# A change to a kernel

A Trainium2 kernel in Tile. Each change is traced through the code before it is run; then its result is given, and at the end why.

## The inputs

From the reference program:

~~~python
D_MODEL = 1024
BATCH = 1
SEQ = 1024
DEPTH = 2
N_HEADS = D_MODEL // 128
QK_NOPE_DIM = 64
QK_ROPE_DIM = 32
QK_HEAD_DIM = QK_NOPE_DIM + QK_ROPE_DIM
V_HEAD_DIM = 64
ATTN_WIDTH = N_HEADS * V_HEAD_DIM
Q_LORA_RANK = D_MODEL // 4
KV_LORA_RANK = D_MODEL // 4
ROPE_THETA = 10000.0
Q_BLOCK = 128
FOURIER_WIDTH = D_MODEL // 2
FOURIER_GROUP_DIM = 128
N_FOURIER_GROUPS = FOURIER_WIDTH // FOURIER_GROUP_DIM
N_BRANCHES = 2
NORM_EPS = 1e-6
IN_WIDTH = (Q_LORA_RANK + KV_LORA_RANK + QK_ROPE_DIM + ATTN_WIDTH
            + 2 * FOURIER_WIDTH + N_BRANCHES * D_MODEL)
kernel_name = "hybrid_mla_fourier_gated_encoder"
_drawn_inputs = setup_inputs
def setup_inputs(seed: int = 0) -> dict:
    key = jax.random.key(seed)
    ks = jax.random.split(key, 14)
    L, D = DEPTH, D_MODEL
    def nrm(k, shape, fan_in):
        return jax.random.normal(k, shape, jnp.float32) * fan_in ** -0.5
    def gain(k, shape):
        return 1.0 + 0.05 * jax.random.normal(k, shape, jnp.float32)
    return {
        "x": jax.random.normal(ks[0], (BATCH, SEQ, D), jnp.float32),
        "norm_g": gain(ks[1], (L, D)),
        "w_in": nrm(ks[2], (L, D, IN_WIDTH), D),
        "q_latent_g": gain(ks[3], (L, Q_LORA_RANK)),
        "kv_latent_g": gain(ks[4], (L, KV_LORA_RANK)),
        "w_uq": nrm(ks[5], (L, Q_LORA_RANK, N_HEADS * QK_HEAD_DIM), Q_LORA_RANK),
        "w_ukv": nrm(ks[6], (L, KV_LORA_RANK, N_HEADS * (QK_NOPE_DIM + V_HEAD_DIM)), KV_LORA_RANK),
        "q_head_g": gain(ks[7], (L, QK_HEAD_DIM)),
        "k_head_g": gain(ks[8], (L, QK_HEAD_DIM)),
        "w_attn_proj": nrm(ks[9], (L, ATTN_WIDTH, D), ATTN_WIDTH),
        "w_fourier_proj": nrm(ks[10], (L, FOURIER_WIDTH, D), FOURIER_WIDTH),
        "b_merge": 0.1 * jax.random.normal(ks[11], (L, N_BRANCHES, D), jnp.float32),
        "w_out": nrm(ks[12], (L, D, D), D) * (2 * DEPTH) ** -0.5,
    }
def setup_inputs(seed=0):
    import zlib
    import numpy as np
    out = dict(_drawn_inputs(seed))
    spreads = {}
    factors = {'norm_g': 4.523,
     'q_latent_g': 8.0,
     'kv_latent_g': 8.0,
     'w_uq': 3.629,
     'w_ukv': 3.277,
     'q_head_g': 8.0,
     'k_head_g': 8.0,
     'w_attn_proj': 3.274,
     'b_merge': 8.0}
    for name, (base, spread) in spreads.items():
        noise = np.random.default_rng([zlib.crc32(name.encode()), seed]).standard_normal(out[name].shape)
        drawn = base * np.exp(spread * noise) if base else spread * noise
        out[name] = __import__('jax').numpy.asarray(drawn.astype(out[name].dtype))
    for name, factor in factors.items():
        out[name] = (out[name] * factor).astype(out[name].dtype)
    return out
~~~

## The kernel

This version passes the check below. Parts that the changes do not touch are left out, as marked.

~~~python
from contextlib import ExitStack
import numpy as np
import concourse.bacc as bacc
import concourse.bass as bass
import concourse.tile as tile
from concourse import mybir
from concourse.bass_utils import run_bass_kernel_spmd
from concourse.masks import make_identity
F32 = mybir.dt.float32
F32R = mybir.dt.float32r
AF = mybir.ActivationFunctionType
ALU = mybir.AluOpType
AX = mybir.AxisListType
L, D, S, P = 2, 1024, 1024, 128
H, NOPE, ROPE, DK, DV = 8, 64, 32, 96, 64
KD = D // P
ST = S // P
NG = 4
EPS = 1e-6
CW = 544
KV = 2 * DV + ROPE
# ... lines 22 to 35 stand in the diff
    return ap.bitcast(F32)
class Trunk:
    def __init__(self, ctx, tc, io):
        self.tc, self.nc, self.io = tc, tc.nc, io
        nc = self.nc
# ... lines 41 to 47 stand in the diff
        d = lambda name, shape: self.dram.tile(shape, F32, name=name)
# ... lines 49 to 54 stand in the diff
        self.kv_d = d("kv_d", [P, ST, H, KV])
        self.filler = None
        self.first = {}
        c = self.const
        self.rb = c.tile([P, S], F32, name="rb")
        make_identity(nc, self.rb[:, 0:P])
        self.identr = c.tile([P, P], F32R, name="identr")
        nc.vector.tensor_copy(self.identr, self.rb[:, 0:P])
        self.ident = f(self.identr)
        self.ones = c.tile([P, 1], F32, name="ones")
        nc.vector.memset(self.ones, 1.0)
        warm = c.tile([P, 1], F32, name="warm")
# ... lines 67 to 69 left out
        self.ng = c.tile([P, L, KD], F32, name="ng")
        nc.sync.dma_start(self.ng, io["norm_g"].rearrange("l p k -> p l k"))
        self.r = c.tile([P, ST], F32, name="r")
    def constants(self):
        nc, io, c = self.nc, self.io, self.const
# ... lines 75 to 78 left out
        self.bm = c.tile([P, L, 2, KD], F32, name="bm")
# ... lines 80 to 88 left out
        self.cs = c.tile([P, 2, ST, 16], F32, name="cs")
        nc.sync.dma_start(self.cs, io["rope"].rearrange("j p t d -> p j t d"))
    def psum(self, name, tr=1, fl=3):
        self.tr_n, self.fl_n, self.attn = tr, fl, tr == 2
        if self.ps_ctx is not None:
            self.ps_ctx.close()
        self.ps_ctx = ExitStack()
        self.ps = self.ps_ctx.enter_context(self.tc.tile_pool(name=name, bufs=2, space=bass.MemoryType.PSUM))
    def mm_ps(self, name):
        return self.ps.tile([P, 1024], F32, tag="mm", name=name)
    def tr_ps(self, name):
        return self.ps.tile([P, 512], F32, tag="tr", bufs=self.tr_n, name=name)
    def pv_ps(self, name):
        if not self.attn:
            return self.fl_ps(name)
        return self.ps.tile([P, 512], F32, tag="pv", bufs=1, name=name)
    def fl_ps(self, name):
        return self.ps.tile([P, 512], F32, tag="fl", bufs=self.fl_n, name=name)
    def stage(self, src, name):
        t = self.io_p.tile([P, S], F32, tag="st", name=name)
        if src is not None:
            self.nc.sync.dma_start(t, src)
        return t
    def split_pool(self, src, hi, lo):
        nc = self.nc
        nc.gpsimd.tensor_scalar(hi, src, 1.0, 1.0, op0=ALU.mult, op1=ALU.mult)
        nc.gpsimd.tensor_tensor(lo, src, f(hi), op=ALU.subtract)
    def split_fast(self, src, hi, lo):
# ... lines 117 to 138 stand in the diff
            nc.vector.tensor_tensor(lo[:, k:k + step, :], r, f(hi[:, k:k + step, :]), op=ALU.subtract)
        return hi, lo
    def mm3(self, out, pairs):
        n = len(pairs)
        for i, (ah, al, bh, bl) in enumerate(pairs):
            self.nc.tensor.matmul(out, ah, bh, start=(i == 0), stop=False)
# ... lines 145 to 158 stand in the diff
            nc.scalar.activation(hi, ps, AF.Copy)
            nc.vector.tensor_tensor(lo, ps, f(hi), op=ALU.subtract)
        else:
            nc.scalar.activation(hi, ps, AF.Copy, scale=scale)
            nc.vector.scalar_tensor_tensor(lo, ps, scale, f(hi), op0=ALU.mult, op1=ALU.subtract)
    def rstd(self, out, ss, n):
        nc = self.nc
        nc.vector.tensor_scalar(ss, ss, 1.0 / n, EPS, op0=ALU.mult, op1=ALU.add)
        w = 1
        for d in out.shape[1:]:
            w *= d
        nc.gpsimd.tensor_tensor(out, ss, self.mhalf[:, :w], op=ALU.pow)
    def fill(self, n=1):
        for _ in range(n):
            if self.filler is not None:
                next(self.filler, None)
    def feed(self, l, t, xt, pool, xg):
# ... lines 176 to 194 left out
    def bcast(self):
        nc = self.nc
        for c in range(2):
            tp = self.tr_ps(f"rb{c}")
# ... lines 199 to 202 left out
    def tables(self, pool):
# ... lines 204 to 206 left out
        nc.gpsimd.dma_start(t, self.io["tables"])
        alt = pool.tile([1, 1, 258], F32R, name="t_alt")
        nc.gpsimd.dma_start(alt[:, 0, :], self.io["alt"][0])
        out, at = {"alt": alt}, 0
        for n, c in w.items():
            out[n] = t[:, :, at:at + c]
            at += c
        return out
    def u_products(self, l, i, xg, feed=None):
        nc = self.nc
        if i == 0:
            ab, dc = self.mm_ps("ab"), self.mm_ps("dc")
# ... lines 219 to 225 stand in the diff
                k = 2 * kp + kk
                if feed:
# ... lines 228 to 244 stand in the diff
        mult, add, sub = ALU.mult, ALU.add, ALU.subtract
        for i in range(2):
            banks = self.first.pop("banks", None) or self.u_products(l, i, xg)
            if i == 1:
                self.bcast()
            t = lambda j, n: fp.tile([P, 512], F32, tag=f"h{j}", name=f"{n}{i}")
            r = [self.r[:, 2 * j + i:2 * j + i + 1] for j in range(4)]
            V = nc.vector
            a, b, e, e2 = t(0, "ua"), t(1, "ub"), t(2, "ue"), t(3, "ue2")
            nc.scalar.activation(a, banks[0], AF.Copy, scale=r[0])
            nc.scalar.activation(b, banks[1], AF.Copy, scale=r[1])
            V.scalar_tensor_tensor(e, banks[2], r[2], a, op0=mult, op1=add)
            V.scalar_tensor_tensor(a, banks[2], r[2], a, op0=mult, op1=sub)
            V.scalar_tensor_tensor(e2, banks[3], r[3], b, op0=mult, op1=add)
            V.scalar_tensor_tensor(b, banks[3], r[3], b, op0=mult, op1=sub)
# ... lines 260 to 271 left out
            for g in range(NG):
                hi, lo = [self.part(fold, g, j)[:, :, i, :] for j in range(2)]
# ... lines 274 to 278 left out
    def fourier(self, g, fold, T, pool, mid):
        nc = self.nc
        add, sub = ALU.add, ALU.subtract
        V = nc.vector
        fh, fl = [self.part(fold, g, j) for j in range(2)]
        def pos(out, kind, tab, extra=False):
# ... lines 285 to 288 left out
            for i in range(2):
                ah, al = fh[:, kind, i, :], fl[:, kind, i, :]
# ... lines 291 to 293 left out
        A = [pool.tile([P, 2, 2, P], F32R, tag=f"h{j}", name=f"A{j}_{g}") for j in range(2)]
        B = [pool.tile([P, 2, 2, P], F32R, tag=f"h{j + 2}", name=f"B{j}_{g}") for j in range(2)]
# ... lines 296 to 309 left out
    def channels(self, g, AB, T, pool, mid):
        nc = self.nc
        add, sub = ALU.add, ALU.subtract
        V = nc.vector
        A, B = AB
# ... lines 315 to 325 left out
        F = pool.tile([P, S], F32, tag="F", bufs=2, name=f"F{g}")
# ... lines 327 to 329 left out
    def gate(self, g, F, z, mid, gF):
        nc = self.nc
        V = nc.vector
        V.tensor_copy(mid[3][:, g, :], z[:, 512:1024:256])
        V.tensor_tensor(F, F, z, op=ALU.mult)
# ... lines 335 to 337 left out
    def middle(self, m_ps, pool, mid, gF):
        nc = self.nc
        V = nc.vector
# ... lines 341 to 343 left out
        V.tensor_tensor(G, G, mid[3], op=ALU.mult)
        for g in range(NG):
            hi, lo = [gF[g][:, j, 512:1024:256] for j in range(2)]
            nc.scalar.activation(hi, G[:, g], AF.Copy)
            V.tensor_tensor(lo, G[:, g], f(hi), op=ALU.subtract)
    def phase_a(self, l, xg, fp, gF):
        nc, io = self.nc, self.io
        mult = ALU.mult
        T = None
        fold = [self.slot(f"fold{g}") for g in range(NG)]
        mid = [fp.tile([P, NG], F32R, name=f"mid{j}") for j in range(2)]
        mid += [fp.tile([P, NG], F32, name="mid2"), fp.tile([P, NG, 2], F32, name="mid3")]
        def make_z(g):
            ps = self.fm(self.wtile(io["w_fm"][l, ZF0 + g], KD, f"wz{g}"), xg, KD, f"zf{g}")
            z = fp.tile([P, S], F32, tag="z", bufs=2, name=f"zs{g}")
            nc.vector.tensor_tensor(z, ps, self.rb, op=mult)
            s = self.stage(None, f"zsig{g}")
            nc.scalar.activation(s, z, AF.Sigmoid)
# ... lines 362 to 368 stand in the diff
                self.folded_u(l, xg, fp, fold)
            elif kind == "z":
                zs[g] = make_z(g)
            elif kind == "T":
                T = self.tables(fp)
            elif kind == "F":
                ABs[g] = self.fourier(g, fold, T, fp, mid)
            elif kind == "M":
                m_ps = self.fl_ps("m_ps")[:, 0:NG]
                ch = T["chan"]
                self.mm3(m_ps, [(ch[:, 0, 0:P], ch[:, 1, 0:P], mid[0], mid[1])])
            elif kind == "C":
                Fs[g] = self.channels(g, ABs.pop(g), T, fp, mid)
            elif kind == "f":
                self.fill(g)
# ... lines 384 to 426 stand in the diff
        pool = ctx.enter_context(self.tc.tile_pool(name=f"wc{l}{half}", bufs=1, side=self.os))
        self.w_c = self.wmat(pool, self.io["w_c"][l][:, :, a:a + n], [P, KD, n], 2, f"wc{half}")
        return ctx
    def latent(self, l, half, xg, w_pool, lat, cp, cb):
        tc, nc, io = self.tc, self.nc, self.io
        n = (256, 288)[half]
        ss = cp.tile([P, ST], F32, name=f"ssc{half}")
        rr = cp.tile([P, ST], F32, name=f"rrc{half}")
        wh, wl = self.w_c
        for t in range(ST):
            ts = slice(t * P, (t + 1) * P)
            ps = self.mm_ps(f"c{half}{t}")[:, :n]
            for k in range(KD):
                nc.tensor.matmul(ps, xg[0][:, k, ts], wh[:, k, :], start=(k == 0), stop=False)
# ... lines 441 to 452 left out
        for k in range(2):
            for c in range(2):
                tp = self.tr_ps(f"lt{half}{k}{c}")
                for j in range(4):
                    nc.tensor.transpose(tp[:, j * P:(j + 1) * P], cb[:, c * 4 + j, k * P:(k + 1) * P], self.ident)
                cs = slice(c * 512, c * 512 + 512)
# ... lines 459 to 462 left out
        mult = ALU.mult
# ... lines 464 to 471 left out
    def queries(self, l, lat, up):
        nc, io, rt = self.nc, self.io, self.rt
        mult, add = ALU.mult, ALU.add
        w = self.wmat(up, io["w_uq"][l], [P, 2, H * DK], 1, "wuq")
        for t in range(ST):
            ts = slice(t * P, (t + 1) * P)
# ... lines 478 to 483 left out
            Q = up.tile([P, 2, 4, DK], F32, tag="Q", bufs=2, name=f"Q{t}")
# ... lines 485 to 500 left out
    def keys(self, l, lat, up, kpe, ssk):
        nc, io = self.nc, self.io
        mult, add = ALU.mult, ALU.add
        w = self.wmat(up, io["w_ukv"][l], [P, 2, H * 128], 1, "wukv")
        for t in range(ST):
            ts = slice(t * P, (t + 1) * P)
# ... lines 507 to 512 left out
            R = up.tile([P, H, KV], F32, tag="KV", bufs=2, name=f"KV{t}")
# ... lines 514 to 520 left out
            self.rstd(ss[:, 1], ss[:, 0], DK)
            rk = ss[:, 1].unsqueeze(2)
            nc.vector.tensor_tensor(kn, kn, rk.broadcast_to([P, H, NOPE]), op=mult)
            nc.gpsimd.tensor_tensor(R[:, :, 128:KV], kpe[:, t, :].unsqueeze(1).broadcast_to([P, H, ROPE]), rk.broadcast_to([P, H, ROPE]), op=mult)
            nc.sync.dma_start(self.kv_d[:, t], R)
            self.fill(F_KV[t])
    def layer(self, l, xg, x_ctx, res_d, out_d):
        tc, nc, io = self.tc, self.nc, self.io
        sub, mult, add = ALU.subtract, ALU.mult, ALU.add
        self.xs, self.os = (("right", "left"), ("left", "right"))[l % 2]
        xs, os = self.xs, self.os
        g_ctx = ExitStack()
        gp = g_ctx.enter_context(tc.tile_pool(name=f"g{l}", bufs=1, side=os))
        self.slot = lambda name: gp.tile([P, 2, S], F32R, tag="slot", bufs=NG, name=f"{name}_{l}")
# ... lines 535 to 543 stand in the diff
            kpe = bp.tile([P, ST, ROPE], F32, name="kpe")
            ssk = bp.tile([P, ST], F32, name="ssk")
            for half in range(2):
                if half == 0:
                    self.fill(F_PRE[0])
                    wcp = self.load_c(l, 0)
                else:
                    self.fill(F_PRE[1])
                with tc.tile_pool(name=f"lat{l}{half}", bufs=1, side=xs) as lp:
                    lat = [lp.tile([P, 2, S], F32R, name=f"lat{half}{j}") for j in range(2)]
                    with tc.tile_pool(name=f"c{l}{half}", bufs=1, side=xs) as cp:
                        cb = cp.tile([P, ST, 288], F32, name=f"cb{half}")
                        self.latent(l, half, xg, wcp, lat, cp, cb)
                        if half == 0:
                            wcp = self.load_c(l, 1)
                        if half:
                            kp = cb[:, :, 256:288]
                            tmp = cp.tile([P, ST, ROPE], F32, name="ktmp")
                            nc.vector.tensor_tensor(tmp, kp, kp, op=mult)
                            nc.vector.tensor_reduce(ssk, tmp, axis=AX.X, op=add)
                            nc.vector.tensor_tensor(kpe, kp, rt[:, 2], op=mult)
                            nc.vector.tensor_tensor(tmp[:, :, 0:16], kp[:, :, 16:32], rt[:, 3, :, 0:16], op=mult)
                            nc.vector.tensor_tensor(tmp[:, :, 16:32], kp[:, :, 0:16], rt[:, 3, :, 16:32], op=mult)
                            nc.vector.tensor_tensor(kpe, kpe, tmp, op=add)
                    with tc.tile_pool(name=f"u{l}{half}", bufs=1, side=xs) as up:
                        if half == 0:
                            self.queries(l, lat, up)
                        else:
                            self.keys(l, lat, up, kpe, ssk)
# ... lines 573 to 597 stand in the diff
            self.split_pool(f(KVh)[:, :, 0:DV], V[:, :, 0:DV], V[:, :, DV:2 * DV])
            kT = [ap.tile([DK, S], F32R, tag=f"kT{j}", bufs=B_KT, name=f"kT{j}_{h}") for j in range(2)]
            for cc in range(2):
                cs = slice(cc * 512, cc * 512 + 512)
                tp = self.tr_ps(f"kt{h}{cc}")
# ... lines 603 to 617 stand in the diff
        t = c * 4 + j
        js = slice(j * P, (j + 1) * P)
        halves = []
        nm2 = ap.tile([P, 2], F32, tag="nm2", bufs=4, name=f"nm2{h}{t}")
        for kc in range(2):
            ks = slice(kc * 512, kc * 512 + 512)
            s_ps = self.ps.tile([P, 512], F32, tag="s", bufs=B_S, name=f"s{h}{t}{kc}")
            self.mm3(s_ps, [(qT[0][:, js], qT[1][:, js], kT[0][:, ks], kT[1][:, ks])])
            nc.vector.tensor_reduce(nm2[:, kc:kc + 1], s_ps, axis=AX.X, op=ALU.max)
            halves.append(s_ps)
        nm = ap.tile([P, 1], F32, tag="nm", bufs=4, name=f"nm{h}{t}")
        nc.vector.tensor_reduce(nm, nm2, axis=AX.X, op=ALU.max, negate=True)
# ... lines 630 to 637 left out
    def values(self, u, k, ap):
# ... lines 639 to 642 left out
        if k < ST:
            tp = self.tr_ps(f"pt{h}{c}{k}")
            for j in range(4):
                nc.tensor.transpose(tp[:, j * P:(j + 1) * P].bitcast(F32R), u["P"][j][k // 4][:, (k % 4) * P:(k % 4 + 1) * P], self.identr)
            pT = [ap.tile([P, 512], F32R, tag=f"pT{j}", bufs=B_PT, name=f"pT{j}_{h}{c}{k}") for j in range(2)]
        last = k == ST
        for kk, q, at in [x for x in u["due"] if last or x[2] <= k]:
            nc.tensor.matmul(u["o"], u["V"][:, kk, :], q[0], start=(u["n"] == 0), stop=False)
            u["n"] += 1
            nc.tensor.matmul(u["o"], u["V"][:, kk, :], q[1], start=False, stop=(u["n"] == ST))
        u["due"] = [x for x in u["due"] if not (last or x[2] <= k)]
        if k < ST:
            if k in POOL_K:
                pf = ap.tile([P, 512], F32, tag="pf", bufs=B_PF, name=f"pf{h}{c}{k}")
                nc.scalar.activation(pf, tp, AF.Copy)
                self.split_pool(pf, pT[0], pT[1])
                u["due"].append((k, pT, k + D2))
# ... lines 660 to 675 stand in the diff
                    if what == "S" and nxt:
                        self.scores(nxt, j, ap, sum_e)
# ... lines 678 to 685 stand in the diff
            if hh == 0 and c == 0:
                oU = ap.tile([P, S], F32, tag="oU", bufs=1, name=f"oU{hp}")
            o_ps = cur["o"]
            mine = slice(hh * DV, (hh + 1) * DV)
            rest = slice((1 - hh) * DV, (2 - hh) * DV)
            nc.scalar.activation(oU[mine, cs], o_ps[rest, :], AF.Copy)
            nc.vector.tensor_tensor(oU[mine, cs], o_ps[mine, :], oU[mine, cs], op=ALU.add)
            if hh and c:
                rinv = ap.tile([P, 2, ST], F32, tag="rinv", name=f"rinv{hp}")
                sv = sum_e[:, 2 * hp:2 * hp + 2]
                nc.vector.tensor_tensor(rinv, sv[:, :, :, 0], sv[:, :, :, 1], op=ALU.add)
                nc.vector.reciprocal(rinv, rinv)
                za = self.stage(self.za_d[hp], f"za{hp}")
                R = self.stage(None, f"R{hp}").rearrange("p (t j d) -> p t j d", t=ST, j=2)
                nc.gpsimd.tensor_scalar(R, rinv.rearrange("p j t -> p t j").unsqueeze(3).broadcast_to([P, ST, 2, DV]), 1.0, 1.0, op0=ALU.mult, op1=ALU.mult)
                for cc in range(2):
                    ccs = slice(cc * 512, cc * 512 + 512)
                    tp = self.tr_ps(f"rb{hp}{cc}")
                    for j in range(4):
                        nc.tensor.transpose(tp[:, j * P:(j + 1) * P], R[:, cc * 4 + j].rearrange("p j d -> p (j d)"), self.ident)
                    nc.vector.tensor_tensor(oU[:, ccs], tp, oU[:, ccs], op=ALU.mult)
                    nc.gpsimd.tensor_tensor(za[:, ccs], za[:, ccs], oU[:, ccs], op=ALU.mult)
                if hp < H // 2 - 1:
                    nc.sync.dma_start(self.og_d[hp], za)
            cur = nxt
        return za
# ... lines 712 to 721 stand in the diff
        with tc.tile_pool(name=f"og{l}", bufs=1, side=os) as op_:
            oG = [op_.tile([P, 4, S], F32R, name=f"oG{j}") for j in range(2)]
            mT = [mp.tile([P, KD, S], F32R, name=f"mT{j}") for j in range(2)]
            for t in range(4):
# ... lines 726 to 737 stand in the diff
                nc.vector.tensor_tensor(mT[1][:, t, :], sa, f(mT[0][:, t, :]), op=sub)
        last = l + 1 == L
        n_ctx = ExitStack()
        if not last:
            xp = n_ctx.enter_context(tc.tile_pool(name=f"x{l + 1}", bufs=1, side=os))
            xg = [xp.tile([P, KD, S], F32R, name=f"xg{l + 1}{j}") for j in range(2)]
# ... lines 744 to 750 stand in the diff
                    nc.sync.dma_start(dst[:, cs], xr[:, cs])
                if not last:
                    self.feed(l + 1, t, xr, op_, xg)
            if not last:
                self.norm(op_)
        m_ctx.close()
        return None if last else (xg, n_ctx)
    def run(self):
        tc, nc, io = self.tc, self.nc, self.io
# ... lines 760 to 772 stand in the diff
                t = p.tile([P, S], F32, tag="x", bufs=8, name=f"x{k}")
                nc.sync.dma_start(t, io["xT"][k])
                if k == 0:
                    load_wu(1)
                self.feed(0, k, t, p, xg)
            self.first["banks"] = self.u_products(0, 0, xg, feed)
            self.constants()
            self.norm(p)
        res = io["xT"]
        for l in range(L):
            og = self.layer(l, xg, x_ctx, res, io["out"])
            nxt = self.merge(l, og, x_ctx, res, io["out"])
            if nxt:
                xg, x_ctx = nxt
# ... lines 787 to 797 left out
def _pair(a):
    hi = _round12(a)
    return np.stack([hi, _round12(a - hi)]).astype(np.float32)
def _constants():
# ... lines 802 to 812 left out
    def rows(t):
# ... lines 814 to 821 left out
    half = ROPE // 2
# ... lines 823 to 848 left out
def kernel(**inputs):
# ... lines 850 to 853 left out
    io = {k: nc.dram_tensor(f"in_{k}", a.shape, mybir.dt.from_np(a.dtype), kind="ExternalInput").ap() for k, a in arrays.items()}
    io["out"] = nc.dram_tensor("out_0", (KD, P, S), F32, kind="ExternalOutput").ap()
# ... lines 856 to 861 left out
~~~

## The check

Each version is built for the chip and then run in the instruction-level simulator with its race detector on. The run must end, and the outputs must be finite and agree with the reference within bounds. A version can fail by a data race, a semaphore race, a deadlock, NaN or inf, wrong values, a read of memory that it has not written, or a refusal by the build. The simulator fills memory that was never written with NaN and refuses most reads of bytes that still belong to an earlier tile. Tile gives a tile its slot at its first write; tiles of one tag take their slots in the order in which the code first writes them, while other ready work may be reordered; a deadlock over slots is found when the kernel is built. The race detector takes semaphore waits and drains, with what follows from them, as order. Queue order serves between TensorE's matmuls and transposes, except in the row-tile case below; on another engine it does not order a compute instruction's write after an earlier compute instruction's read, whatever the distance. It also counts as data races, when nothing orders them, two engines on one PSUM bank and 32-partition quadrant, reads included; two matmuls from different row tiles of one tiling mode into one bank and quadrant; and two Pool instructions in which different Q7 cores both read or both write the same 16 partitions, the cores being counted from each operand's start partition. A wait on an engine's compute instruction covers its earlier compute instructions. Most reads of SBUF or PSUM bytes last written under another tensor's name are refused, padding included.

## Change 1, to the kernel above

~~~diff
--- before.py
+++ after.py
@@ -22,14 +22,15 @@
 POOL_K = (0, 2, 4)
 D1, D2 = 2, 4
 B_ST = 3
-F_PRE = (1, 2)
-F_C = (0, 1, 0, 1, 0, 0, 0, 1)
+F_PRE = (1, 1)
+F_C = (0, 1, 0, 0, 0, 1, 0, 0)
 F_LAT = (2, 2)
-F_Q = (0, 1, 0, 1, 0, 1, 1, 0)
-F_KV = (0, 0, 0, 2, 0, 3, 0, 0)
-F_ATT = (0, 0, 0, 0, 2, 0, 0, 0, 0, 0, 0, 0, 0, 0, 0, 1, 0, 1, 0, 0, 0, 1, 0, 0, 0, 1, 0, 0, 0, 1, 0, 0, 0, 1, 0, 0, 0, 0, 0, 0, 0, 1, 0, 0, 0, 1, 0, 0, 0, 1, 0, 0, 0, 0, 0, 0, 0, 1, 0, 0, 0, 0, 0, 1)
-B_P, B_E, B_PT, B_KT, B_PF, B_S = (6, 8), 4, 4, 2, 2, 3
-ORD = "SFVV"
+F_Q = (0, 1, 0, 1, 0, 1, 0, 1)
+F_KV = (0, 0, 0, 1, 0, 1, 0, 0)
+AHEAD, BEHIND = 3, 2
+B11, T2, B21, T3, T1, T4, B22 = range(7)
+B_P, B_E, B_PT, B_KT, B_PF, B_S = (8, 8), 6, 4, 2, 2, 5
+ORD = "SVV"
 SEQ = ('u z0 T F0 z1 C0 G0 F1 z2 C1 F2 G1 C2 F3 z3 M C3 G2 G3', 'u z0 T F0 z1 C0 G0 F1 z2 C1 F2 G1 C2 F3 z3 G2 M C3 G3')
 U0, ZF0, GA0, GF0 = 4, 8, 12, 20
 def f(ap):
@@ -41,7 +42,7 @@
         self.ps_ctx = None
         pool = lambda name, bufs, **k: ctx.enter_context(tc.tile_pool(name=name, bufs=bufs, **k))
         self.const = pool("const", 1, side="left")
-        self.wp = pool("wp", 2, side="left")
+        self.wp = pool("wp", 1, side="left")
         self.io_p = pool("stage", B_ST, side="left")
         self.psum("p0")
         self.dram = pool("spill", 1, space=bass.MemoryType.DRAM)
@@ -49,6 +50,7 @@
         self.x1_d = d("x1_d", [KD, P, S])
         self.mf_d = d("mf_d", [KD, P, S])
         self.ga_d = d("ga_d", [KD, P, S])
+        self.gf_d = d("gf_d", [KD, P, S])
         self.za_d = d("za_d", [H // 2, P, S])
         self.og_d = d("og_d", [H // 2, P, S])
         self.q_d = d("q_d", [P, ST, H, DK])
@@ -117,22 +119,26 @@
         nc = self.nc
         nc.scalar.activation(hi, src, AF.Copy)
         nc.vector.tensor_tensor(lo, src, f(hi), op=ALU.subtract)
-    def wtile(self, src, K, name, rows=None):
-        nc = self.nc
-        raw = self.wp.tile([P, 1024], F32, tag="raw", name=f"{name}_r")
-        hi = self.wp.tile([P, 1024], F32R, tag="hi", name=f"{name}_h")
-        lo = self.wp.tile([P, 1024], F32R, tag="lo", name=f"{name}_l")
-        n = K * P
-        nc.sync.dma_start(raw[:, :n], src)
-        self.split_pool(raw[:, :n], hi[:, :n], lo[:, :n])
-        v = lambda t: t[:, :n].rearrange("p (k m) -> p k m", k=rows or K)
-        return v(hi), v(lo)
+    def raw(self, src, n, name):
+        t = self.wp.tile([P, 1024], F32, tag="raw", bufs=3, name=name)
+        self.nc.sync.dma_start(t[:, :n], src)
+        return t
+    def op_tiles(self, name):
+        return [self.wp.tile([P, 512], F32R, tag=t, bufs=4, name=f"{name}_{t}") for t in ("hi", "lo")]
+    def wtile(self, src, n, name, width=P):
+        raw = self.raw(src, n * width, f"{name}_r")
+        out = []
+        for j in range(0, n * width, 512):
+            hi, lo = self.op_tiles(f"{name}{j}")
+            self.split_pool(raw[:, j:j + 512], hi, lo)
+            out += [(hi[:, k:k + width], lo[:, k:k + width]) for k in range(0, 512, width)]
+        return out
     def wmat(self, pool, src, shape, step, name):
         nc = self.nc
         hi = pool.tile(shape, F32R, name=f"{name}_h")
         lo = pool.tile(shape, F32R, name=f"{name}_l")
         for k in range(0, shape[1], step):
-            raw = self.wp.tile([P, 1024], F32, tag="raw", name=f"{name}_r{k}")
+            raw = self.wp.tile([P, 1024], F32, tag="raw", bufs=3, name=f"{name}_r{k}")
             r = raw[:, :step * shape[2]].rearrange("p (k m) -> p k m", k=step)
             nc.sync.dma_start(r, src[:, k:k + step, :])
             nc.scalar.activation(hi[:, k:k + step, :], r, AF.Copy)
@@ -145,14 +151,21 @@
             self.nc.tensor.matmul(out, ah, bl, start=False, stop=False)
             self.nc.tensor.matmul(out, al, bh, start=False, stop=(i == n - 1))
     def fmc(self, ps, w, rhs, K, c):
-        (wh, wl), (rh, rl) = w, rhs
         cs = slice(c * 512, c * 512 + 512)
-        self.mm3(ps, [(wh[:, k, :], wl[:, k, :], rh[:, k, cs], rl[:, k, cs]) for k in range(K)])
+        self.mm3(ps, [(*w[k], rhs[0][:, k, cs], rhs[1][:, k, cs]) for k in range(K)])
     def fm(self, w, rhs, K, name):
         ps = self.mm_ps(name)
         for c in range(2):
             self.fmc(ps[:, c * 512:c * 512 + 512], w, rhs, K, c)
         return ps
+    def fm_part(self, ps, w, rhs, ks, K):
+        for c in range(2):
+            cs = slice(c * 512, c * 512 + 512)
+            for k in ks:
+                wh, wl = w[k]
+                self.nc.tensor.matmul(ps[:, cs], wh, rhs[0][:, k, cs], start=(k == 0), stop=False)
+                self.nc.tensor.matmul(ps[:, cs], wl, rhs[0][:, k, cs], start=False, stop=False)
+                self.nc.tensor.matmul(ps[:, cs], wh, rhs[1][:, k, cs], start=False, stop=(k == K - 1))
     def evac(self, ps, hi, lo, scale=None):
         nc = self.nc
         if scale is None:
@@ -219,7 +232,7 @@
             banks = [ab[:, 0:512], ab[:, 512:1024], dc[:, 0:512], dc[:, 512:1024]]
         else:
             banks = [self.tr_ps("u_a"), self.fl_ps("u_b"), self.fl_ps("u_d"), self.fl_ps("u_c")]
-        load = lambda kp: self.wtile(self.io["w_u"][l, kp], KD, f"wu{i}{kp}", 2)
+        load = lambda kp: self.wtile(self.io["w_u"][l, kp], 2, f"wu{i}{kp}", 512)
         nxt = None
         for kp in range(KD // 2):
             for kk in range(2):
@@ -228,17 +241,17 @@
                     feed(k)
                 if kk == 0:
                     if kp == 0:
-                        w = self.first.pop("u", None) if feed else load(0)
+                        w = self.first["u"] if feed else load(0)
                     else:
                         w = nxt
                 if kk == (1 if feed else 0) and kp + 1 < KD // 2:
                     nxt = load(kp + 1)
-                wh, wl = w
+                wh, wl = w[kk]
                 for j in range(4):
                     ts = slice((2 * j + i) * P, (2 * j + i + 1) * P)
-                    nc.tensor.matmul(banks[j], xg[0][:, k, ts], wh[:, kk, :], start=(k == 0), stop=False)
-                    nc.tensor.matmul(banks[j], xg[0][:, k, ts], wl[:, kk, :], start=False, stop=False)
-                    nc.tensor.matmul(banks[j], xg[1][:, k, ts], wh[:, kk, :], start=False, stop=(k == KD - 1))
+                    nc.tensor.matmul(banks[j], xg[0][:, k, ts], wh, start=(k == 0), stop=False)
+                    nc.tensor.matmul(banks[j], xg[0][:, k, ts], wl, start=False, stop=False)
+                    nc.tensor.matmul(banks[j], xg[1][:, k, ts], wh, start=False, stop=(k == KD - 1))
         return banks
     def folded_u(self, l, xg, fp, fold):
         nc = self.nc
@@ -362,7 +375,7 @@
             nc.gpsimd.tensor_tensor(z, z, s, op=mult)
             return z
         zs, Fs, ABs = {}, {}, {}
-        self.filler = self.fill_f(l, xg, gF)
+        self.filler = None
         for step in SEQ[l].split():
             kind, g = step[0], int(step[1:] or 0)
             if kind == "u":
@@ -384,43 +397,178 @@
             elif kind == "G":
                 self.gate(g, Fs.pop(g), zs.pop(g), mid, gF)
         self.middle(m_ps, fp, mid, gF)
-    def fill_f(self, l, xg, gF):
+    def gate_a(self, l, t, xg, bank):
         nc, io = self.nc, self.io
+        w = self.wtile(io["w_fm"][l, t], KD, f"waa{l}{t}")
+        s = self.stage(None, f"saa{l}{t}")
+        for c in range(2):
+            cs = slice(c * 512, c * 512 + 512)
+            ps = bank(f"aa{l}{t}{c}")
+            self.fmc(ps, w, xg, KD, c)
+            nc.vector.tensor_tensor(s[:, cs], ps, self.rb[:, cs], op=ALU.mult)
+            if c == 1:
+                e = self.stage(None, f"e{l}{t}")
+                nc.scalar.activation(e, s, AF.Sigmoid)
+                nc.gpsimd.tensor_tensor(s, s, e, op=ALU.mult)
+                nc.sync.dma_start(self.za_d[t], s)
+            yield
+    def fill_b(self, l, xg, gF):
+        nc, io = self.nc, self.io
+        yield from self.gate_a(l, 0, xg, self.fl_ps)
         for t in range(KD):
-            w = self.wtile(io["w_fm"][l, GF0 + t], KD, f"wgf{t}")
-            s = self.stage(None, f"sgf{t}")
+            w = self.wtile(io["w_fp"][l, t], NG, f"wyf{l}{t}")
+            s = self.stage(None, f"syf{l}{t}")
             for c in range(2):
                 cs = slice(c * 512, c * 512 + 512)
-                ps = self.fl_ps(f"gf{t}{c}")
-                self.fmc(ps, w, xg, KD, c)
-                nc.vector.tensor_tensor(s[:, cs], ps, self.rb[:, cs], op=ALU.mult)
+                ps = self.fl_ps(f"yf{l}{t}{c}")
+                self.mm3(ps, [(*w[k], gF[k][:, 0, cs], gF[k][:, 1, cs]) for k in range(NG)])
+                nc.scalar.activation(s[:, cs], ps, AF.Copy)
+                if c:
+                    nc.sync.dma_start(self.mf_d[t], s)
                 yield
-            nc.scalar.activation(s, s, AF.Sigmoid, bias=self.bm[:, l, 1, t:t + 1])
-            w = self.wtile(io["w_fp"][l, t], NG, f"wyf{t}")
-            for c in range(2):
-                cs = slice(c * 512, c * 512 + 512)
-                ps = self.fl_ps(f"yf{t}{c}")
-                self.mm3(ps, [(w[0][:, k, :], w[1][:, k, :], gF[k][:, 0, cs], gF[k][:, 1, cs]) for k in range(NG)])
-                nc.vector.tensor_tensor(s[:, cs], ps, s[:, cs], op=ALU.mult)
-            nc.sync.dma_start(self.mf_d[t], s)
+        yield from self.gate_a(l, 1, xg, self.fl_ps)
+    def mix(self, l, k, y0, y1):
+        nc = self.nc
+        sub = ALU.subtract
+        for y, t in ((y0, k), (y1, k + 4)):
+            nc.scalar.activation(y, y, AF.Copy, scale=self.ng[:, l, t:t + 1])
+        b11, b12, b21, b22 = y0[:, 0:512], y0[:, 512:S], y1[:, 0:512], y1[:, 512:S]
+        nc.gpsimd.tensor_tensor(b11, b12, b11, op=sub)
+        nc.vector.tensor_tensor(b12, b22, b12, op=sub)
+        nc.gpsimd.tensor_tensor(b22, b22, b11, op=sub)
+        nc.gpsimd.tensor_tensor(b21, b21, b22, op=sub)
+        for i, t in ((T2, b22), (T3, b12), (T1, b11), (T4, b21)):
+            self.split_fast(t, self.X[i][0][:, k], self.X[i][1][:, k])
+    def gates(self, l, xg, x_ctx, res_d):
+        tc, nc = self.tc, self.nc
+        xs, os = self.xs, self.os
+        self.psum(f"pc{l}", 2)
+        self.hd_ctx = ExitStack()
+        self.hp = self.hd_ctx.enter_context(tc.tile_pool(name=f"hd{l}", bufs=1, side=os))
+        self.load_head(0)
+        t1 = self.hd_ctx.enter_context(tc.tile_pool(name=f"T14{l}", bufs=1, side=os))
+        half = lambda k0, c: [x[:, k0:k0 + 4, c * 512:c * 512 + 512] for x in xg]
+        self.X = {B11: half(0, 0), B21: half(4, 0), B22: half(4, 1)}
+        mk = lambda p, i: [p.tile([P, 4, 512], F32R, name=f"X{i}{j}_{l}") for j in range(2)]
+        self.X |= {i: mk(t1, i) for i in (T1, T4)}
+        t_ctx = ExitStack()
+        t2 = t_ctx.enter_context(tc.tile_pool(name=f"T23{l}", bufs=1, side=os))
+        self.X |= {i: mk(t2, i) for i in (T2, T3)}
+        early = []
+        def turn():
+            t_ctx.close()
+            self.ep = self.hd_ctx.enter_context(tc.tile_pool(name=f"early{l}", bufs=2, side=os))
+            st = {}
+            early.append(st)
+            early.append(self.prep(l, 0, 0, st))
+            early.append(self.prep(l, 0, 1, st))
+        with tc.tile_pool(name=f"ct{l}", bufs=1, side=xs) as cp:
+            jobs = [("gf", GF0 + 2 * i) for i in range(4)] + [("ga", GA0 + 2 * i) for i in range(4)]
+            stream = self.stream(l, jobs, cp, turn)
+            next(stream)
+            std = (x for t in (2, 3) for x in self.gate_a(l, t, xg, self.tr_ps))
+            for k in range(4):
+                y = [cp.tile([P, S], F32, tag="ct", bufs=4, name=f"y{l}{k}{j}") for j in range(2)]
+                for j in range(2):
+                    nc.sync.dma_start(y[j], res_d[k + 4 * j])
+                self.mix(l, k, *y)
+                next(std)
+            for _ in std:
+                pass
+            for _ in stream:
+                pass
+        x_ctx.close()
+        return early
+    def stream(self, l, jobs, cp, turn):
+        nc, io = self.nc, self.io
+        add, sub = ALU.add, ALU.subtract
+        J = len(jobs)
+        steps = [(0, 0), (0, 2), (1, 0), (1, 2)]
+        steps += [(j, i) for j in range(J) for i in ((1, 3, 4, 5, 6) if j < 2 else range(7))]
+        loads = [s for s in steps if s[1] < 2]
+        last = {(j, r): max(steps.index((j, i)) for i in ((0, 1, 2) if r == 0 else (1, 5))) for j in range(J) for r in range(2)}
+        R, ops, sums, banks, tiles, due = {}, {}, {}, {}, {}, []
+        bank = lambda tag, name: self.ps.tile([P, 512], F32, tag=tag, bufs=2, name=name)
+        def pump(n):
+            while len(R) < len(loads) and (len(R) < 3 or last[loads[len(R) - 3]] < n):
+                j, i = loads[len(R)]
+                R[j, i] = self.raw(io["w_fm"][l, jobs[j][1] + i], S, f"wf{l}{j}{i}")
+        def prep(n):
+            if n >= len(steps):
+                return
+            pump(n)
+            j, i = steps[n]
+            half = lambda r, h: R[j, r][:, h * 512:h * 512 + 512]
+            if i == 1:
+                s1, s2, s3, s4 = sums[j] = [cp.tile([P, 512], F32, tag=f"s{m}", name=f"S{m}_{l}{j}") for m in range(1, 5)]
+                nc.gpsimd.tensor_tensor(s1, half(1, 0), half(1, 1), op=add)
+                nc.gpsimd.tensor_tensor(s2, s1, half(0, 0), op=sub)
+                nc.gpsimd.tensor_tensor(s3, half(0, 0), half(1, 0), op=sub)
+                nc.gpsimd.tensor_tensor(s4, half(0, 1), s2, op=sub)
+            if i in (0, 2, 5):
+                src = half(i == 5, i != 0)
+            else:
+                src = sums[j][(None, 1, None, 2, 0, None, 3)[i]]
+            ops[n] = self.op_tiles(f"A{l}{j}{i}")
+            self.split_fast(src, *ops[n])
+            pump(n + 1)
+        def finish(j, m, t):
+            kind, t0 = jobs[j]
+            g = kind == "gf"
+            n = t0 + m - (GF0 if g else GA0)
+            nc.scalar.activation(t, t, AF.Sigmoid, bias=self.bm[:, l, int(g), n:n + 1])
+            nc.sync.dma_start((self.gf_d if g else self.ga_d)[n], t)
+        for n in range(AHEAD):
+            prep(n)
+        yield
+        V = nc.vector
+        lo, hi = slice(0, 512), slice(512, 1024)
+        for n, (j, i) in enumerate(steps):
+            prep(n + AHEAD)
+            tag = ("b1", "bx", "b1", "bx", "bz", "bx", "bz")[i]
+            fresh = i in (0, 1, 4)
+            if fresh:
+                banks[j, tag] = bank(tag, f"{tag}_{l}{j}")
+            b = banks[j, tag]
+            ah, al = ops.pop(n)
+            bh, bl = self.X[i]
+            for k in range(4):
+                ks = slice(k * P, k * P + P)
+                nc.tensor.matmul(b, ah[:, ks], bh[:, k, :], start=(fresh and k == 0), stop=False, skip_group_check=True)
+                nc.tensor.matmul(b, ah[:, ks], bl[:, k, :], start=False, stop=False, skip_group_check=True)
+                nc.tensor.matmul(b, al[:, ks], bh[:, k, :], start=False, stop=(k == 3), skip_group_check=True)
+            if i == 0 or (i == 2 and j < 2):
+                m = int(i == 0)
+                tiles[j, m] = cp.tile([P, S], F32, tag="ct", bufs=4, name=f"c{l}{j}{m}")
+            a, t = tiles.get((j, 0)), tiles[j, 1]
+            if i == 0:
+                nc.scalar.activation(t[:, lo], b, AF.Copy)
+            elif i == 1:
+                if j >= 2:
+                    a = tiles[j, 0] = cp.tile([P, S], F32, tag="ct", bufs=4, name=f"c{l}{j}0")
+                V.tensor_tensor(a[:, hi], b, t[:, lo], op=add)
+            elif i == 2:
+                V.tensor_tensor(a[:, lo], b, self.rb[:, lo], op=ALU.mult)
+            elif i == 3:
+                V.tensor_tensor(t[:, hi], b, t[:, lo], op=add)
+            elif i == 4:
+                V.tensor_tensor(t[:, hi], b, t[:, hi], op=add)
+            elif i == 5:
+                V.tensor_tensor(t[:, lo], b, t[:, lo], op=add)
+            else:
+                V.tensor_tensor(a[:, hi], b, a[:, hi], op=add)
+            if i > 3:
+                x, cs = (a, hi) if i == 6 else (t, lo if i == 5 else hi)
+                due.append((n + BEHIND - 1, lambda x=x, cs=cs: nc.gpsimd.tensor_tensor(x[:, cs], x[:, cs], self.rb[:, cs], op=ALU.mult)))
+                if i > 4:
+                    due.append((n + BEHIND, lambda j=j, m=int(i == 5), x=x: finish(j, m, x)))
+            while due and due[0][0] <= n:
+                due.pop(0)[1]()
+            if (j, i) == (J - 1, 3):
+                turn()
             yield
-    def fill_a(self, l, xg):
-        nc, io = self.nc, self.io
-        for i, t, dst in [("a", t, self.za_d) for t in range(4)] + [("g", t, self.ga_d) for t in range(KD)]:
-            w = self.wtile(io["w_fm"][l, t if i == "a" else GA0 + t], KD, f"w{i}a{t}")
-            s = self.stage(None, f"s{i}a{t}")
-            for c in range(2):
-                cs = slice(c * 512, c * 512 + 512)
-                ps = self.fl_ps(f"{i}a{t}{c}")
-                self.fmc(ps, w, xg, KD, c)
-                nc.vector.tensor_tensor(s[:, cs], ps, self.rb[:, cs], op=ALU.mult)
-                if c == 1:
-                    if i == "a":
-                        e = self.stage(None, f"e{t}")
-                        nc.scalar.activation(e, s, AF.Sigmoid)
-                        nc.gpsimd.tensor_tensor(s, s, e, op=ALU.mult)
-                    nc.sync.dma_start(dst[t], s)
-                yield
+        for _, do in due:
+            do()
     def load_c(self, l, half):
         a, n = ((0, 256), (256, 288))[half]
         ctx = ExitStack()
@@ -535,9 +683,7 @@
         gF = []
         with tc.tile_pool(name=f"fo{l}", bufs=1, side=os) as fp:
             self.phase_a(l, xg, fp, gF)
-        s_ctx = ExitStack()
-        sp = s_ctx.enter_context(tc.tile_pool(name=f"s{l}", bufs=1, side=xs))
-        sum_e = sp.tile([P, H, ST, 2], F32, name="sum_e")
+        self.filler = self.fill_b(l, xg, gF)
         with tc.tile_pool(name=f"b{l}", bufs=1, side=xs) as bp:
             rt = self.rt = bp.tile([P, 4, ST, ROPE], F32, name="rt")
             self.rope_tables(l)
@@ -573,25 +719,26 @@
         for _ in self.filler:
             pass
         g_ctx.close()
-        self.filler = self.fill_a(l, xg)
-        a_ctx = ExitStack()
-        ap = a_ctx.enter_context(tc.tile_pool(name=f"at{l}", bufs=2, side=xs))
-        self.load_head(0, ap)
-        self.fill(8)
+        self.filler = None
+        early = self.gates(l, xg, x_ctx, res_d)
+        s_ctx = ExitStack()
+        sp = s_ctx.enter_context(tc.tile_pool(name=f"s{l}", bufs=1, side=xs))
+        sum_e = sp.tile([P, H, ST, 2], F32, name="sum_e")
+        ap = s_ctx.enter_context(tc.tile_pool(name=f"at{l}", bufs=2, side=xs))
         self.psum(f"pa{l}", 2, 2)
-        og = self.attention(l, ap, sum_e)
-        a_ctx.close()
+        og = self.attention(l, ap, sum_e, early)
         s_ctx.close()
+        self.hd_ctx.close()
         return og
-    def load_head(self, h, ap):
-        nc = self.nc
+    def load_head(self, h):
+        nc, ap = self.nc, self.hp
         Qh = ap.tile([P, ST, DK], F32R, tag="Qh", bufs=1, name=f"Qh{h}")
         nc.sync.dma_start(f(Qh), self.q_d[:, :, h, :])
         KVh = ap.tile([P, ST, KV], F32R, tag="KVh", bufs=1, name=f"KVh{h}")
         nc.sync.dma_start(f(KVh), self.kv_d[:, :, h, :])
         self.loaded = Qh, KVh
-    def prep(self, l, h, c, ap, st):
-        nc = self.nc
+    def prep(self, l, h, c, st):
+        nc, ap = self.nc, self.ep
         if c == 0:
             Qh, KVh = self.loaded
             V = ap.tile([P, ST, 2 * DV], F32R, tag="V", name=f"V{h}")
@@ -603,15 +750,15 @@
                 for j in range(4):
                     nc.tensor.transpose(tp[:DK, j * P:(j + 1) * P].bitcast(F32R), KVh[:, cc * 4 + j, DV:KV], self.identr)
                 self.evac(tp[:DK], kT[0][:, cs], kT[1][:, cs], self.hg[:DK, l, 1:2])
-            st["Q"], st["kT"], st["V"] = Qh, kT, V
+            st[h] = Qh, kT, V
         qT = [ap.tile([DK, 512], F32R, tag=f"qT{j}", name=f"qT{j}_{h}{c}") for j in range(2)]
         if c == 1 and h + 1 < H:
-            self.load_head(h + 1, ap)
+            self.load_head(h + 1)
         tp = self.tr_ps(f"qt{h}{c}")
         for j in range(4):
-            nc.tensor.transpose(tp[:DK, j * P:(j + 1) * P].bitcast(F32R), st["Q"][:, c * 4 + j, :], self.identr)
+            nc.tensor.transpose(tp[:DK, j * P:(j + 1) * P].bitcast(F32R), st[h][0][:, c * 4 + j, :], self.identr)
         self.evac(tp[:DK], qT[0], qT[1], self.hg[:DK, l, 0:1])
-        return {"h": h, "c": c, "qT": qT, "kT": st["kT"], "V": st["V"], "P": []}
+        return {"h": h, "c": c, "qT": qT, "kT": st[h][1], "V": st[h][2], "P": []}
     def scores(self, u, j, ap, sum_e):
         nc = self.nc
         h, c, qT, kT = u["h"], u["c"], u["qT"], u["kT"]
@@ -660,16 +807,17 @@
             else:
                 self.evac(tp, pT[0], pT[1])
                 u["due"].append((k, pT, k + D1))
-    def attention(self, l, ap, sum_e):
+    def attention(self, l, ap, sum_e, early):
         nc = self.nc
         units = [(h, c) for h in range(H) for c in range(2)]
-        st = {}
-        cur = self.prep(l, 0, 0, ap, st)
+        st, cur, second = early
         for j in range(4):
             self.scores(cur, j, ap, sum_e)
         oU = None
         for i, (h, c) in enumerate(units):
-            nxt = self.prep(l, *units[i + 1], ap, st) if i + 1 < len(units) else None
+            nxt = None
+            if i + 1 < len(units):
+                nxt = second if i == 0 else self.prep(l, *units[i + 1], st)
             for j in range(4):
                 k = 2 * j
                 for what in ORD:
@@ -678,8 +826,6 @@
                     elif what == "V":
                         self.values(cur, k, ap)
                         k += 1
-                    elif what == "F":
-                        self.fill(F_ATT[4 * i + j])
             self.values(cur, ST, ap)
             cs = slice(c * 512, c * 512 + 512)
             hh, hp = h % 2, h // 2
@@ -712,10 +858,7 @@
     def merge(self, l, og3, x_ctx, res_d, out_d):
         tc, nc, io = self.tc, self.nc, self.io
         sub, mult, add = ALU.subtract, ALU.mult, ALU.add
-        for _ in self.filler:
-            pass
         self.psum(f"pm{l}")
-        x_ctx.close()
         xs, os = self.xs, self.os
         m_ctx = ExitStack()
         mp = m_ctx.enter_context(tc.tile_pool(name=f"m{l}", bufs=1, side=xs))
@@ -726,12 +869,21 @@
                 o = self.stage(self.og_d[t], f"og{t}") if t < 3 else og3
                 nc.scalar.activation(oG[0][:, t, :], o, AF.Copy)
                 nc.vector.tensor_tensor(oG[1][:, t, :], o, f(oG[0][:, t, :]), op=sub)
+            opened = {}
+            def ya(t, ks):
+                if t not in opened:
+                    opened[t] = self.mm_ps(f"ya{t}"), self.wtile(io["w_ap"][l, t], 4, f"wa{l}{t}")
+                self.fm_part(*opened[t], oG, ks, 4)
+            for t in range(2):
+                ya(t, range(3))
             for t in range(KD):
-                sa = op_.tile([P, S], F32, tag="sa", bufs=2, name=f"sa{t}")
+                sa, sf = [op_.tile([P, S], F32, tag=n, bufs=2, name=f"{n}{l}{t}") for n in ("sa", "sf")]
                 nc.sync.dma_start(sa, self.ga_d[t])
-                nc.scalar.activation(sa, sa, AF.Sigmoid, bias=self.bm[:, l, 0, t:t + 1])
+                nc.sync.dma_start(sf, self.gf_d[t])
                 mf = self.stage(self.mf_d[t], f"mfl{t}")
-                ps = self.fm(self.wtile(io["w_ap"][l, t], 4, f"wa{t}"), oG, 4, f"ya{t}")
+                ya(t, (3,) if t < 2 else range(4))
+                ps = opened[t][0]
+                nc.gpsimd.tensor_tensor(mf, mf, sf, op=mult)
                 nc.vector.tensor_tensor(sa, ps, sa, op=mult)
                 nc.vector.tensor_tensor(sa, sa, mf, op=add)
                 nc.scalar.activation(mT[0][:, t, :], sa, AF.Copy)
@@ -744,7 +896,13 @@
         with tc.tile_pool(name=f"xo{l}", bufs=1, side=xs) as op_:
             for t in range(KD):
                 xr = self.stage(res_d[t], f"xr{t}")
-                ps = self.fm(self.wtile(io["w_o"][l, t], KD, f"wo{t}"), mT, KD, f"xo{t}")
+                w = self.wtile(io["w_o"][l, t], KD, f"wo{t}")
+                if t == 0:
+                    ps = self.mm_ps("xo0")
+                    self.fm_part(ps, w, mT, range(KD - 1), KD)
+                    self.fm_part(ps, w, mT, (KD - 1,), KD)
+                else:
+                    ps = self.fm(w, mT, KD, f"xo{t}")
                 dst = out_d[t] if last else self.x1_d[t]
                 for cs in (slice(0, 512), slice(512, S)) if last and t == KD - 1 else (slice(0, S),):
                     nc.vector.tensor_tensor(xr[:, cs], ps[:, cs], xr[:, cs], op=add)
@@ -760,13 +918,12 @@
         x_ctx = ExitStack()
         xp = x_ctx.enter_context(tc.tile_pool(name="x0", bufs=1, side="right"))
         xg = [xp.tile([P, KD, S], F32R, name=f"xg0{j}") for j in range(2)]
-        raw = self.wp.tile([P, 1024], F32, tag="raw", name="wu0_r")
-        wu = [self.wp.tile([P, 1024], F32R, tag=t, name=f"wu0_{t}") for t in ("hi", "lo")]
-        self.first["u"] = [w.rearrange("p (k m) -> p k m", k=2) for w in wu]
+        raw = self.wp.tile([P, 1024], F32, tag="raw", bufs=3, name="wu0_r")
+        self.first["u"] = [self.op_tiles(f"wu0{k}") for k in range(2)]
         def load_wu(k):
             cs = slice(k * 512, k * 512 + 512)
             nc.sync.dma_start(raw[:, cs], io["w_u"][0, 0][:, cs])
-            self.split_fast(raw[:, cs], wu[0][:, cs], wu[1][:, cs])
+            self.split_fast(raw[:, cs], *self.first["u"][k])
         load_wu(0)
         with tc.tile_pool(name="x0s", bufs=1, side="left") as p:
             def feed(k):
~~~

### Trace

1. Hunks in order.
- Constants: fill counts, AHEAD/BEHIND, block indices 0..6, B_P, B_E, B_S=5, ORD; F_ATT goes.
- `wp` gets bufs=1 with tags raw×3, hi×4, lo×4; `gf_d` is a new DRAM tile.
- `wtile` returns a list of (hi, lo) slices; `fmc` and `fm_part` follow it.
- `u_products` indexes `w[kk]`.
- `phase_a` has no filler; `fill_b` replaces `fill_f`/`fill_a`.
- `gates`, `mix` and `stream` are new: PSUM tags b1, bx, bz; SBUF pools hd, T14, T23, ct, early.
- `load_head`/`prep` use `self.hp`/`self.ep` and `st[h]`; attention takes `early`.
- merge multiplies `mf` by `sf`, splits K with `fm_part`, and no longer closes `x_ctx`.
- run: `first["u"]` is two op pairs.

2. `wtile` shapes. With K=8, width 128, the loop over j=0,512 gives two op pairs of four slices, so w[0..7]. With n=4 there is one pair, w[0..3]. For `u_products`, `2, ..., 512` gives two pairs, each one slice of 512, so `wh, wl = w[kk]` fits. Current and next hold four op tiles, and bufs is 4. `first["u"]` is a list of two [hi, lo] lists and unpacks the same way. Leaving it unpopped is harmless, since only `feed` calls read it.

3. Is the algebra of `stream` right? R[j,0] and R[j,1] are two output tiles, their 512-column halves the two K halves. s1=A21+A22, s2=s1−A11, s3=A11−A21, s4=A12−s2. In `mix`, b11 becomes B12−B11 (T1), b12 becomes B22−B12 (T3), b22 becomes B22−T1 (T2), and b21 becomes B21−T2 (minus the usual T4). Each line reads old values before the line that overwrites them, so Tile orders them that way.
Products: b1 holds A11·B11 (M1), then +A12·B21, giving C11. bx holds s2·T2, then +s3·T3, then +A22·T4. bz holds s1·T1, then +s4·B22.
Evacuation: t lo=M1; a hi=M1+M6; t hi=M1+M6+M7, then +M5, giving C22; t lo=M1+M6+M7−M4, C21; a hi=M1+M6+M5+M3, C12. All four match Winograd's form. `(None, 1, None, 2, 0, None, 3)[i]` picks s2, s3, s1, s4 for i=1, 3, 4, 6, and `half(i == 5, i != 0)` picks A11, A12, A22.

4. Can a bank be added to after its partial sum is read? `start=(fresh and k == 0)` is true only at i=0, 1, 4; later products accumulate where the bits are set. The Trainium skill's PSUM page allows a synchronised read of a partial sum in the middle of a group, and says only TensorE changes those bits. One group lives in each bank, since every bank tile is [P,512] fp32. Tile orders the ACT or Vector read against the next matmul.

5. PSUM counts. pc: tr 2 + b1 2 + bx 2 + bz 2 = 8. `gate_a` gets `self.tr_ps` there, so no fl bank is opened. pa: tr 2 + pv 1 + s 5 = 8, with fl gone along with F_ATT; the line that makes `u["o"]` is left out. pm and p0: mm 4 + tr 1 + fl 3 = 8.

6. Raw slots: can `gates` deadlock? steps = (0,0),(0,2),(1,0),(1,2),(0,1),(0,3)... `next(stream)` loads R00, R10, R01, filling all three raw slots. Then `gate_a` for t=2 asks for a fourth raw. R00's last reader is prep(4), written later in the code. Its sums are Pool instructions on R00 and R01, both already loaded, going to fresh s1..s4 tiles; nothing of `gate_a` stands before them in data. Ready work may be reordered, so R00 frees. A slot whose remaining readers are coded later already occurs: `load_head(h + 1)` precedes the transposes of the old Qh, with bufs=1.
Op tiles: stream steps 0, 1, 2 take three of four; `gate_a` takes one and its second waits on step 0's matmuls. These need xg and b1 only, so they can run. Step 1 needs the ACT copy of M1 into a ct tile, which comes after eight y tiles in four slots; each y frees through `mix`, which uses neither op tiles nor raws. The t=3 raw waits on the t=2 split, then R11 takes its slot. No cycle closes.

7. Later raws. pump(5): last[0,0]=4, so R11 loads, needed at 9. pump(10): last[1,0]=9 and last[0,1]=7, so R20 and R21 load, needed at 14 and 15. Middle: R30 after last[1,1]=12, R31 after last[2,0]=16, needed at 22. No KeyError. s1..s4 at bufs=1: j=0's s4 is read by prep 8, before prep 9 rewrites the tags.

8. ct and `due`. j=0 and 1 open t01, a00, t11, a10, four slots; step 14 waits on t01's store, whose producers are all earlier. Entries from i=4, 5, 6 at n4, n4+1, n4+2 fall due at n4+1; n4+2, n4+3; n4+3, n4+4, already sorted. a lo gets rb at i=2, the other three quarters through `due` before `finish`. The remainder drains at the end. Bias index: gf uses bm[l,1,n], ga bm[l,0,n], as before.

9. `turn` at (7,3). T2's last use is (7,1) and T3's is (7,3); T1, T4 and xg remain. Closing T23 and opening early on the same side keeps stack order. Early holds V 8192 + kT 16384 + qT 8192 = 32768 bytes, exactly T23's size. `early` becomes [st, prep0, prep1], which matches `st, cur, second = early`. Unit (1,0) is prepared at i=1 from `self.loaded`, set by the (0,1) prep.

10. Space in gates, per partition. Visible constants: rb 4096, identr 512, cs 1024, and small tiles, roughly 6000. wp: 12288+8192+8192=28672. stage 12288. xg 65536. hd 3072+5120=8192. T14 32768, T23 32768, ct 16384+8192=24576. The sum is about 210800 against about 212800. About 2 KiB is left for the constants in left-out lines, such as `mhalf` and `hg`, which appear small. It fits on the printed lines. The phases with left-out tiles gain about 4 KiB from wp, and those totals cannot be formed.
Attention: 46976 + 8192 + 32768 + 32768 leaves about 90 KiB, and P, pT, pf, oU and e, as far as their sizes show, need near 70.

11. Lifetimes. `x_ctx.close()` follows ct's exit, so xs is LIFO; s and at open only afterwards. gF is read by `fill_b`, drained by `for _ in self.filler` before `g_ctx.close()`. za_d tiles 0 and 1 come from `fill_b`, 2 and 3 from `std`: four `next(std)` calls cover both halves of both tiles, and the drain loops follow.

12. merge. ya(0) and ya(1) with k=0..2 take both mm tiles, then k=3 ends each group; t=2 waits for t=0's reader. `start=(k == 0)` occurs once per bank. mf_d holds the bare product, and `mf*sf` supplies the gate once on SBUF operands, legal for Pool. Stage: og3 holds one slot, og0..2 rotate through the other two. xo0 covers k=0..6, then 7.

13. Weighing. No certain fault was found. The riskiest new access is `gate_a`'s raw and op tiles while `stream` holds every raw slot; prep(4)'s sums and step 0's matmuls, both ready without it, close it. The residual doubt is SBUF space (H), with about 2 KiB spare, then a slot deadlock. The forecast is that the version passes.

Verdict before the run: it passes the check (chance of passing: 77 in 100).

### Result

The version passed the check. It also gave the right result on a Trainium2 chip.

## Why change 1 passed

A near version read memory that it had not written, or went out of bounds:

~~~text
RuntimeError: Attempt to read data for sbuf tensor c020_3160 (id: 406) accessed memory that's potentially conflicting with
  - c011_2872 (line 542, 
~~~

From that version to this one:

~~~diff
--- before.py
+++ after.py
@@ -538,5 +538,5 @@
                 nc.tensor.matmul(b, ah[:, ks], bl[:, k, :], start=False, stop=False, skip_group_check=True)
                 nc.tensor.matmul(b, al[:, ks], bh[:, k, :], start=False, stop=(k == 3), skip_group_check=True)
-            if i in (0, 2):
+            if i == 0 or (i == 2 and j < 2):
                 m = int(i == 0)
                 tiles[j, m] = cp.tile([P, S], F32, tag="ct", bufs=4, name=f"c{l}{j}{m}")
~~~

The near version broke at the tile that `stream` fills by halves. For `j < 2`, step 2 comes before step 1: it opens `c{l}{j}0` and writes `lo`; step 1 then writes `hi` of that tile. For `j >= 2` the order is 0, 1, 2, so step 1 opens the tile and writes `a[:, hi]`, and step 2 must add `lo` to the same one. `if i == 0 or (i == 2 and j < 2):` keeps it so.

The near version's `if i in (0, 2):` opened a second `c020` at step 2 of job 2. Only `lo` was written there, yet step 6 reads `a[:, hi]`. The message names `c020_3160` against `c011_2872`, and the count agrees: the tiles run `c001`, `c000`, `c011`, `c010`, `c021`, `c020`, `c020`. With `bufs=4` the seventh follows the third, `c011`, into its slot. That the read is step 6's is likely; the message names no instruction.

The deciding rule comes from the checker's statement and the message: most reads of SBUF or PSUM bytes last written under another tensor's name are refused. In this version each quarter is written in its own tile before it is read. The chip run gave the right result.

The trace in hindsight. The forecast was right. Steps 3 and 8 came nearest to the point that decides: step 3 lists what each quarter receives, and step 8 counts "t01, a00, t11, a10, four slots". Neither asks which step opens the `m=0` tile for `j >= 2`, the place the near version broke, so the trace left that point unchecked. The build settles step 10's doubt on space and step 6's on a slot deadlock. Step 10 rested on left-out constants, and its "near 70" for attention was a guess.

To carry over. When a loop fills one tile by halves and its step order differs between early and later trips, check for each order that exactly one step opens the tile, and that every half read later was written in that same tile.
